# A change to a kernel

A Trainium2 kernel in raw Bass. Each change is traced through the code before it is run; then its result is given, and at the end why.

## The inputs

From the reference program:

~~~python
D_MODEL = 1024
BATCH = 1
SEQ = 512
DEPTH = 2
DEC_BATCH = 1
DEC_SEQ = 256
PAST_LEN = 128
GRID_W = 64
N_BRANCH = 3
BRANCH_WIDTH = D_MODEL // 2
ROPE_THETA = 10000.0
EPS = 1e-6
NEG = -1e30
A_QK_DIM = 64
A_V_DIM = 2 * A_QK_DIM
A_HEADS = BRANCH_WIDTH // A_V_DIM
A_QK_WIDTH = 2 * A_HEADS * A_QK_DIM
Q_BLOCK = 128
B_HEAD_DIM = 64
B_HEADS = BRANCH_WIDTH // B_HEAD_DIM
NA_KH = 8
NA_KW = 16
C_GROUPS = ((128, 1), (512, 4), (2048, 16))
C_HEAD_DIM = 128
C_HEADS_PER_GROUP = BRANCH_WIDTH // C_HEAD_DIM
C_HEADS = len(C_GROUPS) * C_HEADS_PER_GROUP
C_QKV_WIDTH = C_HEADS * C_HEAD_DIM
C_QBLOCK = 64
COL_A_Q = 0
COL_A_K = COL_A_Q + A_QK_WIDTH
COL_A_V = COL_A_K + A_QK_WIDTH
COL_B_Q = COL_A_V + BRANCH_WIDTH
COL_B_K = COL_B_Q + BRANCH_WIDTH
COL_B_V = COL_B_K + BRANCH_WIDTH
COL_C_Q = COL_B_V + BRANCH_WIDTH
COL_C_K = COL_C_Q + C_QKV_WIDTH
COL_C_V = COL_C_K + C_QKV_WIDTH
COL_Z = COL_C_V + C_QKV_WIDTH
COL_G = COL_Z + N_BRANCH * BRANCH_WIDTH
def setup_inputs(seed: int = 0) -> dict:
    key = jax.random.key(seed)
    ks = jax.random.split(key, 22)
    f32 = jnp.float32
    def nrm(k, shape, s):
        return jax.random.normal(k, shape, f32) * s
    def gain(k, shape):
        return 1.0 + 0.02 * jax.random.normal(k, shape, f32)
    return {
        'x_prompt': nrm(ks[0], (BATCH, SEQ, D_MODEL), 1.0),
        'x_sample': nrm(ks[1], (DEC_BATCH, DEC_SEQ, D_MODEL), 1.0),
        'c_prompt': nrm(ks[2], (BATCH, D_MODEL), 1.0),
        'c_sample': nrm(ks[3], (DEC_BATCH, D_MODEL), 1.0),
        'ln_g': gain(ks[4], (DEPTH, D_MODEL)),
        'w_ada': nrm(ks[5], (DEPTH, D_MODEL, 3 * D_MODEL), D_MODEL ** -0.5),
        'b_ada': nrm(ks[6], (DEPTH, 3 * D_MODEL), 0.02),
        'w_in': nrm(ks[7], (DEPTH, D_MODEL, IN_WIDTH), D_MODEL ** -0.5),
        'qn_a': gain(ks[8], (DEPTH, A_QK_DIM)),
        'kn_a': gain(ks[9], (DEPTH, A_QK_DIM)),
        'lam_q1': nrm(ks[10], (DEPTH, A_QK_DIM), 0.1),
        'lam_k1': nrm(ks[11], (DEPTH, A_QK_DIM), 0.1),
        'lam_q2': nrm(ks[12], (DEPTH, A_QK_DIM), 0.1),
        'lam_k2': nrm(ks[13], (DEPTH, A_QK_DIM), 0.1),
        'subln_a': gain(ks[14], (DEPTH, A_V_DIM)),
        'qn_b': gain(ks[15], (DEPTH, B_HEAD_DIM)),
        'kn_b': gain(ks[16], (DEPTH, B_HEAD_DIM)),
        'rpb_b': nrm(ks[17], (DEPTH, B_HEADS, 2 * NA_KH - 1, 2 * NA_KW - 1), 0.1),
        'qn_c': gain(ks[18], (DEPTH, C_HEAD_DIM)),
        'kn_c': gain(ks[19], (DEPTH, C_HEAD_DIM)),
        'w_br': nrm(ks[20], (DEPTH, N_BRANCH, BRANCH_WIDTH, D_MODEL), BRANCH_WIDTH ** -0.5),
        'w_out': nrm(ks[21], (DEPTH, D_MODEL, D_MODEL), D_MODEL ** -0.5),
    }
def setup_inputs(seed=0):
    import zlib
    import numpy as np
    out = dict(_drawn_inputs(seed))
    spreads = {}
    factors = {'ln_g': 6.128,
     'qn_a': 8.0,
     'kn_a': 8.0,
     'lam_q1': 8.0,
     'lam_k1': 8.0,
     'lam_q2': 16.746,
     'lam_k2': 4.44,
     'subln_a': 8.0,
     'qn_b': 8.0,
     'kn_b': 8.0,
     'rpb_b': 8.0,
     'qn_c': 8.0,
     'kn_c': 8.0}
    for name, (base, spread) in spreads.items():
        noise = np.random.default_rng([zlib.crc32(name.encode()), seed]).standard_normal(out[name].shape)
        drawn = base * np.exp(spread * noise) if base else spread * noise
        out[name] = __import__('jax').numpy.asarray(drawn.astype(out[name].dtype))
    for name, factor in factors.items():
        out[name] = (out[name] * factor).astype(out[name].dtype)
    return out
~~~

## The kernel

This version passes the check below. Parts that the changes do not touch are left out, as marked.

~~~python
from contextlib import ExitStack
import math
import numpy as np
import concourse.bass as bass
from concourse import mybir
F32 = mybir.dt.float32
F32R = mybir.dt.float32r
BF16 = mybir.dt.bfloat16
U16 = mybir.dt.uint16
ALU = mybir.AluOpType
ACT = mybir.ActivationFunctionType
AX = mybir.AxisListType
P = 128
D = 1024
DEPTH = 2
SEQ, DEC = 512, 256
TOK = SEQ + DEC
KC = D // P
BW = D // 2
HK = BW // P
# ... lines 21 to 29 left out
HEADS = 4
NG = dict(A=1, B=1, C=3)
SEGS = dict(A=4, B=4, C=2)
PIECE = 1536
RING = 4
ADA = 3 * P
ADA_GROUPS = (8, 3)
# ... lines 37 to 42 left out
RPB_PAD = 64
RPB_HEAD = (2 * NA_KH - 1) * (2 * NA_KW - 1)
RPB_ALL = RPB_HEAD + 2 * RPB_PAD
RP = 7 * 31 + 64 + 3
RS = 3 * 31 + 64 + 2
def layer_units(l):
    out, ada = [], [("a", l, e) for e in range(ADA_GROUPS[l])]
# ... lines 50 to 56 stand in the diff
        for n in range(16):
            out.extend((("g", l, kind, n), ("b", l, kind, n)))
# ... lines 59 to 65 stand in the diff
    for h in range(HEADS):
        for g in range(3):
# ... lines 68 to 76 stand in the diff
LAYER_UNITS = [layer_units(l) for l in range(DEPTH)]
UNITS = [u for units in LAYER_UNITS for u in units]
AT = {u: n for n, u in enumerate(UNITS)}
def opened(u):
    if u[0] == "q":
        _, l, kind, h, g, t = u
        if g == 0 and kind in "AB" and h > 0:
# ... lines 84 to 98 stand in the diff
AT_TILE = {a: n for n, a in enumerate(OPENED)}
ATT_AT = {a: n for n, a in enumerate(ATT)}
assert len(ATT) == len(set(ATT)) == DEPTH * 3 * HEADS * TILES
# ... lines 102 to 111 stand in the diff
def pieces_of(u):
    if u[0] == "q":
# ... lines 114 to 121 stand in the diff
    for _p in pieces_of(_u):
        FIRST_USE.setdefault(_p, _n)
        LAST_USE[_p] = _n
# ... lines 125 to 132 left out
def split_slots():
    out, before = {}, 0
    for n, p in enumerate(PIECES):
# ... lines 136 to 138 left out
        before = max(before, min(free + 3, FIRST_USE[p] - 2), 0)
# ... lines 140 to 144 left out
class Tally:
    def __init__(self, sem, events, unit=1):
        self.sem, self.unit = sem, unit
        self.order = list(events)
        self.value = {e: unit * (n + 1) for n, e in enumerate(self.order)}
        self.told = 0
    def at(self, event):
        return self.sem, self.value[event]
    def inc(self, event):
        assert self.order[self.told] == event, (self.order[self.told], event)
        self.told += 1
        return self.sem, self.unit
def build(nc, x_in, c_in, w, w_mod, w_first, rows, cols, ada_first, rpb, ident_in, rope_a, rope_c, mask_c, mask_s, mask_b, lam_c, y):
    ctx = ExitStack()
    with ctx:
        place = [16512]
        t_at = {}
        def sb(name, shape, dt=F32, offset=None):
            size = int(np.prod(shape[1:])) * (2 if dt == U16 else 4)
            at = place[0] if offset is None else offset
            t = nc.alloc_sbuf_tensor_at(name, shape, dt, offset=at)
            if offset is None:
                place[0] += -(-size // 32) * 32
            t_at[name] = at
            return t
# ... lines 170 to 175 left out
        for b in range(RING):
            w_hi.append(sb(f"w_hi{b}", [P, PIECE], F32R))
            w_lo.append(sb(f"w_lo{b}", [P, PIECE], F32R))
            w_raw.append(sb(f"w_raw{b}", [P, PIECE], F32, t_at[f"w_lo{b}"]))
            w_ada.append(sb(f"w_ada{b}", [P, KC, ADA], F32, t_at[f"w_hi{b}"]))
        merged = sb("merged", [P, KC, TOK])
        yz_hi = sb("yz_hi", [P, HK, TOK], F32R)
        yz_lo = sb("yz_lo", [P, HK, TOK], F32R)
# ... lines 184 to 190 stand in the diff
        rstd_all = sb("rstd_all", [P, TOK], F32, slot2)
        sq_sum = sb("sq_sum", [P, TOK], F32, slot2 + 4 * TOK)
        rel_p = sb("rel_p", [P, 2, RP], F32, slot2)
        rel_s = sb("rel_s", [P, 2, RS], F32, slot2 + 4 * 2 * 288)
        bias = [sb(f"bias{b}", [P, 2, 512], F32, slot2 + 4 * (2 * (288 + 160) + 1024 * b)) for b in range(2)]
        assert 2 * (288 + 160) + 2048 <= 3 * TOK + 9 * P
        probs = [sb(f"probs{b}", [P, 1024]) for b in range(2)]
        sig = sb("sig", [P, 2, 512], F32, t_at["probs0"])
# ... lines 199 to 208 left out
        ident = sb("ident", [P, P])
# ... lines 210 to 218 left out
        lamc = sb("lam_c_sb", [P, DEPTH + 1, 2])
        c_t = sb("c_t", [P, KC, 2])
# ... lines 221 to 227 stand in the diff
        lam_prod = sb("lam_prod", [P, 2, 64], F32, t_at["probs1"])
        sub_gain = sb("sub_gain", [P, 1])
        eps = sb("eps", [P, 1])
# ... lines 231 to 244 left out
        ps_proj = pt("ps_proj", 2)
# ... lines 246 to 248 left out
        ps_tr = pt("ps_tr", 1)
        def sem(name):
            return ctx.enter_context(nc.semaphore(name))
        def tally(name, events, unit=1):
            return Tally(sem(name), events, unit)
        layers = range(DEPTH)
# ... lines 255 to 260 left out
        consts_in = sem("consts_in")
        ones_set = sem("ones_set")
        silu_step = sem("silu_step")
        c_ready = sem("c_ready")
        x_loaded = sem("x_loaded")
        c_loaded = sem("c_loaded")
        first_in = [sem(f"first_in{i}") for i in range(4)]
        first_done = tally("first_done", range(4))
        first_copied = tally("first_copied", range(4))
# ... lines 270 to 276 stand in the diff
        w_in = [tally(f"w_in{b}", [p for p in PIECES if SLOT_OF[p] == b], unit=16) for b in range(RING)]
        w_hi_ready = tally("w_hi_ready", SPLIT_ORDER)
        w_lo_ready = tally("w_lo_ready", SPLIT_ORDER)
        mod_raw = tally("mod_raw", adas)
        mod_summed = tally("mod_summed", adas)
        sq_all = tally("sq_all", halves)
        sq_added = tally("sq_added", [(l, n) for l in layers for n in range(2, 14)])
# ... lines 284 to 290 left out
        lam_exp = tally("lam_exp", layers)
        lam_ready = tally("lam_ready", layers)
        xn_ready = tally("xn_ready", [(l, seg, k) for l in layers for seg in range(3) for k in BY_DVE])
        pool_xn_ready = tally("pool_xn_ready", [(l, seg, k) for l in layers for seg in range(3) for k in BY_POOL])
        h_ready = tally("h_ready", [(l, seg, k) for l in layers for seg in range(3) for k in BY_POOL])
        pool_lo_ready = tally("pool_lo_ready", [(l, seg, k) for l in layers for seg in range(3) for k in BY_POOL])
        hi_ready = tally("hi_ready", [(l, seg, k) for l in layers for seg in range(3) for k in range(KC)])
# ... lines 298 to 304 stand in the diff
        ssq_ready = tally("ssq_ready", items)
        ln_ready = tally("ln_ready", items)
# ... lines 307 to 313 left out
        turned_out = tally("turned_out", TURNED)
# ... lines 315 to 322 left out
        bias_ready = tally("bias_ready", [a for a in ATT if a[1] == "B"])
# ... lines 324 to 334 left out
        part_ready = tally("part_ready", [u for u in UNITS if u[0] == "b" and u[2] != "A"])
        def group_of(t):
            return 0 if t < GROUPS[0][1] else 1
        ROPE = dict(A=(cos_a, 32), C=(cos_c, 64))
        def bank_of(u):
# ... lines 340 to 346 stand in the diff
            g0, n, keys = GROUPS[group_of(t)]
            if kind == "A":
                return [(b * P, 0, g0 + b, slice(0, P), slice(0, P)) for b in range(n)]
            if kind == "B":
                return [(m * 512 + b * P, 0, g0 + b, slice(64 * m, 64 * m + 64), slice(64 * m, 64 * m + 64))
                        for m in range(2) for b in range(n)]
            return ([(b * P, 0, g0 + b, slice(0, P), slice(0, P)) for b in range(n)]
# ... lines 354 to 361 stand in the diff
            for i in range(4):
                sp.dma_start(first_ada[i][:], w_first[i]).then_inc(first_in[i], 16)
            for p in PIECES:
                b = SLOT_OF[p]
                if BEFORE_IN_SLOT[p]:
                    sp.wait_ge(*proj_ready.at(UNITS[LAST_USE[BEFORE_IN_SLOT[p]]]))
# ... lines 368 to 372 left out
        def _(pool):
# ... lines 374 to 378 left out
                pool.tensor_tensor(w_lo[b][:, 0:n], w_raw[b][:, 0:n], w_hi[b][:, 0:n].bitcast(F32),
                                   ALU.subtract).then_inc(*w_lo_ready.inc(p))
# ... lines 381 to 387 stand in the diff
                grp = group_of(t)
                table, off, rws = (rel_p, RP - 1 - (3 - t), 8) if grp == 0 else (rel_s, RS - 1 - (2 - 2 * (t - 4)), 4)
                for m in range(2):
                    v = table[:, m, :]
                    win = bass.AP(v.tensor, v.offset + off, [v.ap[0], [-1, 4], [-31, rws], [-4, 16]])
                    mk = mb[:, t, :]
                    mk = bass.AP(mk.tensor, mk.offset, [mk.ap[0], [16, 4], [0, rws], [1, 16]])
                    out = bias[n % 2][:, m, 0:64 * rws].rearrange("p (r k c) -> p r k c", r=4, k=rws)
                    op = pool.tensor_tensor(out, win, mk, ALU.add)
                op.then_inc(*bias_ready.inc(a))
# ... lines 398 to 420 left out
        def _(pe):
            def project(u, out, sta, mov, chunks, between):
                for k in range(chunks):
                    for n, (s, m) in enumerate(((0, 0), (0, 1), (1, 0))):
                        op = pe.matmul(out, sta[s](k), mov[m](k), start=(k == 0 and n == 0),
                                       stop=(k == chunks - 1 and n == 2))
# ... lines 427 to 438 stand in the diff
                    pe.wait_ge(*act_read.at(before))
            def first_modulation():
                for i in range(4):
                    pe.wait_ge(first_in[i], 16)
                    bank = (ps_score if i < 2 else ps_proj)[0:2, (i % 2) * 512:(i % 2) * 512 + 512]
                    for k in range(KC):
                        op = pe.matmul(bank, c_silu[:, k, :], first_ada[i][:, k, :], start=k == 0, stop=k == KC - 1)
# ... lines 446 to 460 left out
            def scores(a):
                l, kind, h, t = a
                g0, n, keys = GROUPS[group_of(t)]
                last = ("q", l, kind, h, 2, t) if kind == "C" else ("q", l, kind, h, 0, g0 + n - 1)
                pe.wait_ge(*turned_out.at(("t", last)))
                if ATT_AT[a]:
                    before = ATT[ATT_AT[a] - 1]
                    pe.wait_ge(*(exp_ready if before[1] == "A" else ntop_ready).at(before))
                if kind == "C":
                    for g in range(3):
                        lo, m = (0, keys) if g == 0 else (keys + (g - 1) * P, P)
                        kk = qkv[h % 2][:, 1, g0 * P:g0 * P + keys] if g == 0 else tile_of("C", h, g, 1, t)
                        op = pe.matmul(ps_score[:, lo:lo + m], tile_of("C", h, g, 0, t), kk, start=True, stop=True)
                else:
                    for m in range(2):
                        rows_ = slice(64 * m, 64 * m + 64)
                        op = pe.matmul(ps_score[:, 512 * m:512 * m + keys], qkv[h % 2][rows_, 0, t * P:(t + 1) * P],
                                       qkv[h % 2][rows_, 1, g0 * P:g0 * P + keys], start=True, stop=True)
                op.then_inc(*score_ready.inc(a))
            def turn_probs(a):
                kind, t = a[1], a[3]
                pe.wait_ge(*(weight_ready if kind == "A" else exp_ready).at(a))
                if ATT_AT[a]:
                    before = ATT[ATT_AT[a] - 1]
                    pe.wait_ge(*pt_act.at(before))
                    if before in pt_dve.value:
                        pe.wait_ge(*pt_dve.at(before))
# ... lines 488 to 490 left out
            def values(a):
                l, kind, h, t = a
                pe.wait_ge(*pt_act.at(a))
                if a in pt_dve.value:
                    pe.wait_ge(*pt_dve.at(a))
                if ATT_AT[a]:
                    pe.wait_ge(*y_ready.at(ATT[ATT_AT[a] - 1]))
                blk = blocks(kind, t)
                for n, (_, g, vt, vc, oc) in enumerate(blk):
                    first = n == 0 or (kind == "B" and n == len(blk) // 2)
                    last = n == len(blk) - 1 or (kind == "B" and n == len(blk) // 2 - 1)
                    op = pe.matmul(ps_pv[:, oc], probs_t[:, n * P:(n + 1) * P], tile_of(kind, h, g, 2, vt)[:, vc],
                                   start=first, stop=last)
                op.then_inc(*pv_ready.inc(a))
            def turn_y(a):
                if TURNED_BEFORE[("y", a)]:
                    pe.wait_ge(*turned_out.at(TURNED_BEFORE[("y", a)]))
                pe.wait_ge(*y_ready.at(a))
                pe.transpose(ps_tr[:, 0:P], y_tok[:], ident[:]).then_inc(*turned_t.inc(("y", a)))
            def turn_unit(u):
                if TURNED_BEFORE[("t", u)]:
                    pe.wait_ge(*turned_out.at(TURNED_BEFORE[("t", u)]))
                if u[0] == "q":
                    pe.wait_ge(*qk_ready.at(u))
                    pe.transpose(ps_tr[:, 0:P], qk[:, 0:P], ident[:])
                    op = pe.transpose(ps_tr[:, P:2 * P], qk[:, P:2 * P], ident[:])
# ... lines 517 to 541 stand in the diff
                bank = bank_of(u)
                if u[0] == "q":
                    _, _, kind, h, g, t = u
                    if t == 0:
                        pe.wait_ge(*w_lo_ready.at(pieces_of(u)[0]))
                    if (kind, h, g) == ("A", 0, 0) and t % 2 == 0:
# ... lines 548 to 553 left out
                    project(u, ps_proj[:, bank:bank + 384], sta, mov, KC, between)
                elif u[0] == "a":
                    b = SLOT_OF[u]
                    pe.wait_ge(*w_in[b].at(u))
                    for k in range(KC):
                        op = pe.matmul(ps_proj[0:2, bank:bank + ADA], c_silu[:, k, :], w_ada[b][:, k, :],
# ... lines 560 to 568 stand in the diff
                    c0, m = COLS[half]
                    b = SLOT_OF[pieces_of(u)[0]]
                    o, chunks = (D, HK) if u[0] == "b" else (0, KC)
# ... lines 572 to 574 left out
                    mov = [lambda k, a=a: a[:, k, c0:c0 + m] for a in ((yz_hi, yz_lo) if u[0] == "b"
                                                                       else (act_hi, act_lo))]
                    if u[0] == "b" and i == 0:
                        pe.wait_ge(*yz_lo_ready.at(("z", l, u[2], 7)))
# ... lines 579 to 590 stand in the diff
        def _(act):
            def load_params(l):
                act.dma_start(row[:], rows[l, 0:768].partition_broadcast(P)).then_inc(params_in.sem, 16)
                act.dma_start(col[:], cols[l]).then_inc(params_in.sem, 16)
            def load_lam(l):
                act.dma_start(row_lam[:], rows[l, 768:1024].partition_broadcast(P)).then_inc(*lam_in.inc(l))
            def high_part(p):
                b, n = SLOT_OF[p], WIDTH[p[0]]
                act.wait_ge(*w_in[b].at(p))
                act.activation(w_hi[b][:, 0:n], w_raw[b][:, 0:n], ACT.Copy).then_inc(*w_hi_ready.inc(p))
            def squares(l, n):
# ... lines 602 to 605 left out
                dst = sq_sum[:, c0:c0 + m] if n < 2 else sq_new[half][:, 0:m]
                act.activation(dst, merged[:, n // 2, c0:c0 + m], ACT.Square).then_inc(*sq_all.inc((l, n)))
# ... lines 608 to 623 stand in the diff
                    act.activation(rstd_all[:, c0:c0 + n], ps_pt[:, c0:c0 + n], ACT.Ln,
                                   bias=eps[:], scale=1.0 / D).then_inc(*ln_all.inc((l, seg)))
# ... lines 626 to 628 left out
                for seg, (half, c0, n) in enumerate(SEGMENTS):
                    for k in range(KC):
                        x = normed[:, k, c0:c0 + n]
                        if k in BY_POOL:
# ... lines 633 to 636 left out
                            act.activation(act_hi[:, k, c0:c0 + n], x, ACT.Copy).then_inc(*hi_ready.inc((l, seg, k)))
                        else:
                            act.wait_ge(*xn_ready.at((l, seg, k)))
                            act.activation(act_hi[:, k, c0:c0 + n], x, ACT.Identity,
                                           bias=mod[:, k, half:half + 1]).then_inc(*hi_ready.inc((l, seg, k)))
            def turn_out(u):
                act.wait_ge(*turned_t.at(("t", u)))
# ... lines 644 to 650 stand in the diff
                                   ACT.Copy).then_inc(*turned_out.inc(("t", u)))
                else:
                    if AT[u] and u in mod_summed.value and mod_summed.order.index(u):
                        act.wait_ge(*mod_summed.at(mod_summed.order[mod_summed.order.index(u) - 1]))
                    act.activation(mod_new[:], ps_tr[:, 0:6], ACT.Copy).then_inc(*turned_out.inc(("t", u)))
            def turn_out_y(a):
                l, kind, h, t = a
                act.wait_ge(*turned_t.at(("y", a)))
                dst = y_t[:, h, t * P:(t + 1) * P]
                if kind == "A":
                    act.activation(dst, ps_tr[:, 0:P], ACT.Copy, scale=sub_gain[:]).then_inc(*turned_out.inc(("y", a)))
                else:
                    act.activation(dst, ps_tr[:, 0:P], ACT.Copy).then_inc(*turned_out.inc(("y", a)))
            def take(u):
                bank = bank_of(u)
                act.wait_ge(*proj_ready.at(u))
                if u[0] == "q":
                    _, _, kind, h, g, t = u
                    act.activation(square[:], ps_proj[:, bank:bank + 256], ACT.Square).then_inc(*sq_ready.inc(u))
# ... lines 670 to 676 stand in the diff
                    if i >= 2:
                        act.wait_ge(*dve_read.at(("z" if u[0] == "z" else "b", *u[1:3], i - 2)))
                    act.activation(sig[:, i % 2, 0:m], ps_proj[:, bank:bank + m],
                                   ACT.Sigmoid).then_inc(*act_read.inc(u))
            def rstds(u):
                kind = u[2]
                segs = SEGS[kind]
                d = 256 // segs
                act.wait_ge(*ssq_ready.at(u))
                act.activation(rstd_ln[:, 0:segs], ssq[:, 0:segs], ACT.Ln, bias=eps[:],
                               scale=1.0 / d).then_inc(*ln_ready.inc(u))
                act.wait_ge(*ln_ready.at(u))
                act.activation(rstd[:, 0:segs], rstd_ln[:, 0:segs], ACT.Exp,
                               scale=-0.5).then_inc(*rstd_ready.inc(u))
            def copy_probs(a):
# ... lines 692 to 695 left out
                act.activation(probs_t[:, 0:n], ps_pt[:, 0:n], ACT.Copy).then_inc(*pt_act.inc(a))
            def exps(a):
# ... lines 698 to 706 left out
                else:
                    for m in range(2):
                        dst = pr[:, 512 * m:512 * m + keys]
                        src = ps_score[:, 512 * m:512 * m + keys] if kind == "A" else dst
# ... lines 711 to 713 left out
            def y_rstds(a):
                n = ATT_AT[a]
                act.wait_ge(*pv_ready.at(a))
                act.wait_ge(*rden_ready.at(a))
                act.activation(square[:, 0:P], ps_pv[:, 0:P], ACT.Square, scale=rden[:, n % 4, 0:1],
                               accum_out=y_ss[:, 0:1]).then_inc(*y_sq.inc(a))
                act.wait_ge(*y_sq.at(a))
                act.activation(y_ss[:, 1:2], y_ss[:, 0:1], ACT.Ln, bias=eps[:],
                               scale=1.0 / P).then_inc(*y_ln.inc(a))
                act.wait_ge(*y_ln.at(a))
                act.activation(y_ss[:, 2:3], y_ss[:, 1:2], ACT.Exp, scale=-0.5).then_inc(*y_rstd.inc(a))
# ... lines 725 to 734 left out
            def begin_output(l):
                act.wait_ge(*proj_ready.at(("b", l, "C", 15)))
                act.wait_ge(*part_ready.at(("b", l, "C", 15)))
                for k in range(KC):
                    act.activation(act_hi[:, k, :], merged[:, k, :], ACT.Copy).then_inc(*out_hi_ready.inc((l, k)))
# ... lines 740 to 754 left out
            for dst, src in ((c_t, c_in), (lamc, lam_c), (ada_b, ada_first)):
                act.dma_start(dst[:], src).then_inc(c_loaded, 16)
# ... lines 757 to 760 left out
            for dst, src in ((ident, ident_in), (cos_a, rope_a), (cos_c, rope_c), (mc_bits, mask_c),
                             (ms_bits, mask_s), (mb_bits, mask_b)):
                act.dma_start(dst[:], src).then_inc(consts_in, 16)
# ... lines 764 to 767 left out
            act.wait_ge(x_loaded, 16 * KC)
# ... lines 769 to 773 left out
            for i in range(4):
                act.wait_ge(*first_done.at(i))
                act.activation(first_row[0:2, i * 512:(i + 1) * 512],
                               (ps_score if i < 2 else ps_proj)[0:2, (i % 2) * 512:(i % 2) * 512 + 512],
# ... lines 778 to 807 stand in the diff
                    act.wait_ge(*qk_ready.at(("q", l, "C", 3, 2, 5)))
                    act.wait_ge(*mod_summed.at(("a", l, ADA_GROUPS[l] - 1)))
                    load_params(l + 1)
                if u1 is not None and u1[0] == "b" and u[0] == "o":
                    if l + 1 < DEPTH:
                        act.wait_ge(*dve_read.at(u1))
# ... lines 814 to 821 left out
            for b in range(2):
                act.wait_ge(*y_kept[b].at((DEPTH - 1, KC - 2 + b)))
        @block.vector
        def _(dve):
# ... lines 826 to 855 left out
            def scale_gain(l):
# ... lines 857 to 862 left out
                else:
                    dve.wait_ge(*mod_summed.at(("a", l - 1, ADA_GROUPS[l - 1] - 1)))
# ... lines 865 to 894 left out
            def item_begin(u):
                _, _, kind, h, g, t = u
                bank = bank_of(u)
# ... lines 898 to 902 left out
                dve.wait_ge(*act_read.at(u))
                if u != items[0]:
                    dve.wait_ge(*qk_ready.at(items[items.index(u) - 1]))
                dve.tensor_tensor(gained[:], ps_proj[:, bank:bank + 256], gains, ALU.mult).then_inc(*dve_read.inc(u))
# ... lines 907 to 918 left out
            def item_end(u):
# ... lines 920 to 940 left out
                src = turned if kind in ROPE else gained
                r = bass.AP(y3.tensor, y3.offset, [y3.ap[0], [1, segs], [0, d]])
                if u != items[0]:
                    dve.wait_ge(*turned_t.at(("t", items[items.index(u) - 1])))
# ... lines 945 to 950 left out
            def tops(a):
# ... lines 952 to 957 left out
                before = UNITS[AT_TILE[a] - 1]
                if before[0] == "b":
                    dve.wait_ge(*(dve_read if before[2] == "A" else part_ready).at(before))
# ... lines 961 to 964 left out
                elif kind == "B":
                    dve.wait_ge(*bias_ready.at(a))
# ... lines 967 to 988 left out
                src = tp[:, 1:2] if kind == "C" else tp
                dst = ntop[:, n % 4, 0:1] if kind == "C" else ntop[:, n % 4, :]
                dve.tensor_scalar(dst, src, -1.0, None, ALU.mult).then_inc(*ntop_ready.inc(a))
# ... lines 992 to 1014 left out
            def scale_y(a):
                l, kind, h, t = a
                n = ATT_AT[a]
                if n:
                    dve.wait_ge(*turned_t.at(("y", ATT[n - 1])))
                if kind == "A":
                    dve.wait_ge(*y_rstd.at(a))
                    dve.tensor_scalar(y_tok[:], ps_pv[:, 0:P], rden[:, n % 4, 0:1], y_ss[:, 2:3],
                                      ALU.mult, ALU.mult).then_inc(*y_ready.inc(a))
                    return
                dve.wait_ge(*rden_ready.at(a))
                dve.wait_ge(*pv_ready.at(a))
                if kind == "B":
                    rd = rden[:, n % 4, :]
                    rd = bass.AP(rd.tensor, rd.offset, [rd.ap[0], [1, 2], [0, 64]])
                    dve.tensor_tensor(y_tok[:].rearrange("p (m d) -> p m d", m=2),
                                      ps_pv[:, 0:P].rearrange("p (m d) -> p m d", m=2), rd, ALU.mult
                                      ).then_inc(*y_ready.inc(a))
                else:
                    dve.tensor_scalar(y_tok[:], ps_pv[:, 0:P], rden[:, n % 4, 0:1], None,
                                      ALU.mult).then_inc(*y_ready.inc(a))
            def modulate(u):
                _, l, e = u
                s0 = 3 * e if l == 0 else FIRST + 3 * e
                n = 2 * min(3, 24 - s0)
                dve.wait_ge(*turned_out.at(("t", u)))
                dve.tensor_tensor(mod[:].rearrange("p f g -> p (f g)")[:, 2 * s0:2 * s0 + n], mod_new[:, 0:n],
                                  col[:, COL_ADA + 2 * s0:COL_ADA + 2 * s0 + n], ALU.add).then_inc(*mod_summed.inc(u))
            def gate(u):
                i = u[3]
                bank = bank_of(u)
                c0, m = COLS[i % 2]
                dve.wait_ge(*act_read.at(u))
                if i >= 2:
# ... lines 1049 to 1056 stand in the diff
            def gated_low(u):
                i = u[3]
                c0, m = COLS[i % 2]
                dve.wait_ge(*yz_hi_ready.at(u))
                dve.tensor_tensor(yz_lo[:, i // 2, c0:c0 + m], prod[:, i % 2, 0:m],
                                  yz_hi[:, i // 2, c0:c0 + m].bitcast(F32), ALU.subtract).then_inc(*yz_lo_ready.inc(u))
            def merge(u):
                _, l, kind, i = u
                bank = bank_of(u)
                c0, m = COLS[i % 2]
                out = merged[:, i // 2, c0:c0 + m]
                dve.wait_ge(*act_read.at(("g", *u[1:])))
                dve.wait_ge(*proj_ready.at(u))
                if kind == "A":
                    if i == 0 and l > 0:
                        for b in range(2):
                            dve.wait_ge(*y_kept[b].at((l - 1, KC - 2 + b)))
# ... lines 1074 to 1082 left out
            def begin_output(l):
# ... lines 1084 to 1087 left out
                dve.wait_ge(*out_lo_ready.at((l, KC - 1)))
# ... lines 1089 to 1091 left out
            def finish_output(u):
                _, l, i = u
                f, half = i // 2, i % 2
                bank = bank_of(u)
# ... lines 1096 to 1098 left out
                if i == 0:
                    dve.wait_ge(*mod_summed.at(("a", l, ADA_GROUPS[l] - 1)))
                dve.wait_ge(*proj_ready.at(u))
                dve.scalar_tensor_tensor(out=merged[:, f, c0:c0 + m], in0=ps_proj[:, bank:bank + m],
                                         scalar=mod[:, 16 + f, half:half + 1], in1=x_old[f % 2][:, c0:c0 + m],
# ... lines 1104 to 1107 left out
            for n in range(2, 14):
                add_squares(0, n)
# ... lines 1110 to 1138 stand in the diff
                    finish_output(u1)
                if u == LAYER_UNITS[l][-1]:
# ... lines 1141 to 1174 left out
def _ada_groups(w_ada):
# ... lines 1176 to 1181 left out
    first = np.stack([_strip(w_ada[0], 512 * i, 512) for i in range(4)])
# ... lines 1183 to 1193 left out
def _weights(w_in, w_br, w_out):
# ... lines 1195 to 1197 left out
    for p, at in STORED.items():
        l = p[1]
        if p[0] == "q":
# ... lines 1201 to 1203 left out
            part = np.concatenate([_strip(w_in[l], x)[:, 4 * half:4 * half + 4] for x in c], axis=2).reshape(P, PIECE)
        elif p[0] == "z":
            part = _strip(w_in[l], z0 + "ABC".index(p[2]) * BW + p[3] * P).reshape(P, D)
        elif p[0] == "m":
            b = "ABC".index(p[2])
            part = np.concatenate([_strip(w_in[l], g0 + b * D + p[3] * P).reshape(P, D),
                                   _strip(w_br[l, b], p[3] * P).reshape(P, BW)], axis=1)
        else:
            part = _strip(w_out[l], p[2] * P).reshape(P, D)
        w[at, :, :part.shape[1]] = part
    return w
def kernel(x_prompt, x_sample, c_prompt, c_sample, ln_g, w_ada, b_ada, w_in, qn_a, kn_a, lam_q1, lam_k1, lam_q2,
# ... lines 1216 to 1230 left out
    rpb = np.pad(npy(rpb_b).reshape(DEPTH, 8, RPB_HEAD), ((0, 0), (0, 0), (RPB_PAD, RPB_PAD)))[:, :, ::-1]
# ... lines 1232 to 1254 left out
~~~

## The check

Each version is built for the chip and then run in the instruction-level simulator with its race detector on. The run must end, and the outputs must be finite and agree with the reference within bounds. A version can fail by a data race, a semaphore race, a deadlock, NaN or inf, wrong values, a read of memory that it has not written, or a refusal by the build. The simulator fills memory that was never written with NaN and refuses most reads of bytes that still belong to an earlier tile.

## Change 1, to the kernel above

~~~diff
--- before.py
+++ after.py
@@ -50,7 +50,7 @@
     def head(kind, h, g=0, middle=False):
         for t in range(TILES):
             out.append(("q", l, kind, h, g, t))
-            if t == 1 and middle and len(ada) > (4 if kind == "A" else 3):
+            if t == 1 and middle and len(ada) > 3:
                 out.append(ada.pop(0))
     def gates_and_merge(kind):
         out.extend(("z", l, kind, n) for n in range(8))
@@ -59,7 +59,6 @@
     for h in range(HEADS):
         head("A", h, middle=h > 0)
     head("B", 0)
-    out.append(ada.pop(0))
     gates_and_merge("A")
     for h in range(1, HEADS):
         head("B", h, middle=True)
@@ -68,9 +67,8 @@
             head("C", h, g)
             if (h, g) == (0, 1):
                 gates_and_merge("B")
-    for n in range(3):
-        out.append(ada.pop(0) if ada else ("n", l, n))
-    assert not ada
+    assert len(ada) == 3
+    out.extend(ada)
     gates_and_merge("C")
     out.extend(("o", l, n) for n in range(16))
     return out
@@ -84,15 +82,14 @@
             return (l, kind, h - 1, t)
         if g == 0 and kind in "BC" and h == 0:
             return (l, "A" if kind == "B" else "B", 3, t)
-        if kind == "C" and g == 2 and t >= 2:
-            return (l, "C", h, t - 2)
-        if kind == "C" and g == 0 and h > 0 and t < 2:
-            return (l, "C", h - 1, 4 + t)
-    if u[0] in "an":
-        n = AT[u]
-        last = AT[("q", u[1], "C", 3, 2, 5)]
-        if 0 < n - last <= 2:
-            return (u[1], "C", 3, 3 + n - last)
+        if kind == "C" and g == 2 and t >= 3:
+            return (l, "C", h, t - 3)
+        if kind == "C" and g == 0 and h > 0 and t < 3:
+            return (l, "C", h - 1, 3 + t)
+    if u[0] == "a":
+        n = AT[u] - AT[("q", u[1], "C", 3, 2, 5)]
+        if n > 0:
+            return (u[1], "C", 3, 2 + n)
     return None
 OPENED = [opened(u) for u in UNITS]
 ATT = [a for a in OPENED if a is not None]
@@ -102,10 +99,10 @@
 def turned_events():
     out = []
     for n, u in enumerate(UNITS):
-        if n >= 2 and OPENED[n - 2] is not None:
-            out.append(("y", OPENED[n - 2]))
-        if n >= 1 and UNITS[n - 1][0] in "qa":
-            out.append(("t", UNITS[n - 1]))
+        if n >= 2 and UNITS[n - 2][0] in "qa":
+            out.append(("t", UNITS[n - 2]))
+        if n >= 3 and OPENED[n - 3] is not None:
+            out.append(("y", OPENED[n - 3]))
     return out
 TURNED = turned_events()
 TURNED_BEFORE = {e: (TURNED[n - 1] if n else None) for n, e in enumerate(TURNED)}
@@ -114,8 +111,6 @@
         return [("q", *u[1:5], half) for half in range(2)]
     if u[0] == "a":
         return [u]
-    if u[0] == "n":
-        return []
     return [({"g": "m", "b": "m"}.get(u[0], u[0]), *u[1:-1], u[-1] // 2)]
 FIRST_USE, LAST_USE = {}, {}
 for _n, _u in enumerate(UNITS):
@@ -184,7 +179,8 @@
         y_t = sb("y_t", [P, HK, TOK], F32, t_at["yz_lo"])
         first_ada.append(sb("first_ada3", [P, KC, 512], F32, t_at["yz_hi"]))
         qkv = [sb(f"qkv{b}", [P, 3, TOK]) for b in range(3)]
-        own = sb("own", [P, 3, 3, P])
+        own_qk = sb("own_qk", [P, 2, 2, P])
+        own_v = sb("own_v", [P, 5, P])
         slot0, slot1, slot2 = (t_at[f"qkv{b}"] for b in range(3))
         x_old = [sb(f"x_old{b}", [P, TOK], F32, slot0 + 4 * TOK * b) for b in range(2)]
         sq_new = [sb(f"sq_new{b}", [P, 512], F32, slot1 + 4 * 512 * b) for b in range(2)]
@@ -221,7 +217,7 @@
         c_silu = sb("c_silu", [P, KC, 2])
         mod = sb("mod", [P, 24, 2])
         ada_b = sb("ada_b", [P, 2 * FIRST])
-        mod_row = sb("mod_row", [P, ADA], F32, t_at["yz_hi"])
+        mod_row = sb("mod_row", [P, 2, ADA], F32, t_at["yz_hi"] + 4 * 3 * TOK)
         mod_new = sb("mod_new", [P, 6])
         gain = sb("gain", [P, KC, 2])
         lam = sb("lam", [P, 4])
@@ -270,7 +266,8 @@
         first_turned = sem("first_turned")
         first_summed = sem("first_summed")
         params_in = tally("params_in", layers, unit=32)
-        rel_in = tally("rel_in", [(l, h) for l in layers for h in range(HEADS)], unit=16 * 6)
+        rel_p_in = tally("rel_p_in", [(l, h) for l in layers for h in range(HEADS)], unit=16 * 2)
+        rel_s_in = tally("rel_s_in", [(l, h) for l in layers for h in range(HEADS)], unit=16 * 4)
         y_kept = [tally(f"y_kept{b}", [(l, f) for l in layers for f in range(b, KC, 2)], unit=16) for b in range(2)]
         x_old_in = [tally(f"x_old_in{b}", [(l, f) for l in layers for f in range(b, KC, 2)], unit=16)
                     for b in range(2)]
@@ -298,7 +295,7 @@
         lo_ready = tally("lo_ready", [(l, seg, k) for l in layers for seg in range(3) for k in BY_DVE])
         out_hi_ready = tally("out_hi_ready", [(l, k) for l in layers for k in range(KC)])
         out_lo_ready = tally("out_lo_ready", [(l, k) for l in layers for k in range(KC)])
-        proj_ready = tally("proj_ready", [u for u in UNITS if u[0] != "n"])
+        proj_ready = tally("proj_ready", UNITS)
         act_read = tally("act_read", [u for u in UNITS if u[0] in "qazg"])
         dve_read = tally("dve_read", [u for u in UNITS if u[0] in "qzbo"])
         sq_ready = tally("sq_ready", items)
@@ -340,7 +337,7 @@
             return (AT[u] % 2) * 512
         def tile_of(kind, h, g, part, t):
             if kind == "C" and g == 2:
-                return own[:, t % 3, part, :]
+                return own_v[:, t % 5, :] if part == 2 else own_qk[:, t % 2, part, :]
             b = 2 if kind == "C" and g == 1 else h % 2
             return qkv[b][:, part, t * P:(t + 1) * P]
         def blocks(kind, t):
@@ -354,8 +351,9 @@
                     + [(keys + (g - 1) * P, g, t, slice(0, P), slice(0, P)) for g in (1, 2)])
         def near(n):
             first = AT[LAYER_UNITS[UNITS[n][1]][0]]
-            return (OPENED[n], OPENED[n - 1] if n - 1 >= first else None, OPENED[n - 2] if n - 2 >= first else None,
-                    UNITS[n - 1] if n - 1 >= first else None, UNITS[n - 2] if n - 2 >= first else None)
+            back = [n - i if n - i >= first else None for i in range(4)]
+            return (*(None if i is None else OPENED[i] for i in back),
+                    *(None if i is None else UNITS[i] for i in back[1:]))
         block = ctx.enter_context(nc.Block())
         @block.sync
         def _(sp):
@@ -381,7 +379,9 @@
             def biases(a):
                 l, _, h, t = a
                 if t == 0:
-                    pool.wait_ge(*rel_in.at((l, h)))
+                    pool.wait_ge(*rel_p_in.at((l, h)))
+                if t == 4:
+                    pool.wait_ge(*rel_s_in.at((l, h)))
                 n = ATT_AT[a]
                 if (l, h, t) not in ((l, 0, 0), (l, 0, 1)):
                     pool.wait_ge(*masked.at(ATT[n - 2]))
@@ -427,12 +427,9 @@
                     between(k)
                 op.then_inc(*proj_ready.inc(u))
             def claim(u):
-                n = AT[u] - 2
-                while n >= 0 and UNITS[n][0] == "n":
-                    n -= 2
-                if n < 0:
+                if AT[u] < 2:
                     return
-                before = UNITS[n]
+                before = UNITS[AT[u] - 2]
                 if before[0] in "qzbo":
                     pe.wait_ge(*dve_read.at(before))
                 elif before[0] in "ag":
@@ -517,25 +514,27 @@
                 else:
                     pe.wait_ge(*act_read.at(u))
                     for s in range(3):
-                        op = pe.transpose(ps_tr[:, 2 * s:2 * s + 2], mod_row[0:2, s * P:(s + 1) * P], ident[0:2, 0:2])
+                        op = pe.transpose(ps_tr[:, 2 * s:2 * s + 2], mod_row[0:2, u[2] % 2, s * P:(s + 1) * P],
+                                          ident[0:2, 0:2])
                 op.then_inc(*turned_t.inc(("t", u)))
             pe.wait_ge(ones_set, 2)
             pe.wait_ge(c_ready, 1)
             first_modulation()
             for n, u in enumerate(UNITS):
                 l = u[1]
-                a0, a1, a2, u1, u2 = near(n)
-                start = u == LAYER_UNITS[l][0]
-                def between(k, chunks=KC):
+                a0, a1, a2, a3, u1, u2, u3 = near(n)
+                def between(k):
                     if k == 1:
-                        if a2 is not None:
-                            turn_y(a2)
+                        if u2 is not None and u2[0] in "qa":
+                            turn_unit(u2)
+                        if a0 is not None:
+                            scores(a0)
                         if a1 is not None:
                             turn_probs(a1)
-                        if a0 is not None:
-                            scores(a0)
-                    if k == min(4, chunks - 1) and a1 is not None:
-                        values(a1)
+                        if a2 is not None:
+                            values(a2)
+                        if a3 is not None:
+                            turn_y(a3)
                     if u[0] == "q" and u[5] == 0 and k == 3:
                         pe.wait_ge(*w_lo_ready.at(pieces_of(u)[1]))
                 claim(u)
@@ -560,9 +559,6 @@
                                        start=k == 0, stop=k == KC - 1)
                         between(k)
                     op.then_inc(*proj_ready.inc(u))
-                elif u[0] == "n":
-                    between(1)
-                    between(4)
                 else:
                     i = u[-1]
                     half = i % 2
@@ -579,12 +575,10 @@
                     if u[0] == "o" and i == 0:
                         pe.wait_ge(*out_lo_ready.at((l, 0)))
                     def and_next(k):
-                        between(k, chunks)
+                        between(k)
                         if u[0] == "o" and i == 0 and k < KC - 1:
                             pe.wait_ge(*out_lo_ready.at((l, k + 1)))
                     project(u, ps_proj[:, bank:bank + m], sta, mov, chunks, and_next)
-                if u1 is not None and u1[0] in "qa":
-                    turn_unit(u1)
                 if u == LAYER_UNITS[l][-1] and l + 1 < DEPTH:
                     mean_squares(l + 1)
         @block.scalar
@@ -608,16 +602,19 @@
             def lambda_exp(l):
                 act.wait_ge(*lam_sums.at(l))
                 act.activation(lam[:, 0:2], lam[:, 0:2], ACT.Exp).then_inc(*lam_exp.inc(l))
-            def load_biases(l, h):
+            rel_base = RPB_ALL - (RPB_PAD + 7 * 31 + 15)
+            def load_prompt_biases(l, h):
                 for m in range(2):
                     src = rpb[l, 2 * h + m]
-                    base = RPB_ALL - (RPB_PAD + 7 * 31 + 15)
-                    act.dma_start(rel_p[:, m, :], bass.AP(src.tensor, src.offset + (base + 3 - RP),
-                                                          [[31, 8], [4, 16], [1, RP]])).then_inc(rel_in.sem, 16)
+                    act.dma_start(rel_p[:, m, :], bass.AP(src.tensor, src.offset + (rel_base + 3 - RP),
+                                                          [[31, 8], [4, 16], [1, RP]])).then_inc(rel_p_in.sem, 16)
+            def load_sample_biases(l, h):
+                for m in range(2):
+                    src = rpb[l, 2 * h + m]
                     for j in range(2):
                         act.dma_start(rel_s[64 * j:64 * j + 64, m, :],
-                                      bass.AP(src.tensor, src.offset + (base + 2 + j - RS),
-                                              [[31, 4], [4, 16], [1, RS]])).then_inc(rel_in.sem, 16)
+                                      bass.AP(src.tensor, src.offset + (rel_base + 2 + j - RS),
+                                              [[31, 4], [4, 16], [1, RS]])).then_inc(rel_s_in.sem, 16)
             def norm(l):
                 for seg, (half, c0, n) in enumerate(SEGMENTS):
                     act.wait_ge(*ms_ready.at((l, half)))
@@ -644,7 +641,7 @@
                 if u[0] == "q":
                     _, _, kind, h, g, t = u
                     if kind == "C" and g == 2:
-                        dst = own[:, t % 3, 0:2, :]
+                        dst = own_qk[:, t % 2, :, :]
                     else:
                         dst = qkv[2 if kind == "C" and g == 1 else h % 2][:, 0:2, t * P:(t + 1) * P]
                     act.activation(dst, ps_tr[:, 0:256].rearrange("p (a b) -> p a b", a=2),
@@ -670,7 +667,7 @@
                     act.activation(tile_of(kind, h, g, 2, t), ps_proj[:, bank + 256:bank + 384],
                                    ACT.Copy).then_inc(*act_read.inc(u))
                 elif u[0] == "a":
-                    act.activation(mod_row[0:2, :], ps_proj[0:2, bank:bank + ADA], ACT.Copy).then_inc(*act_read.inc(u))
+                    act.activation(mod_row[0:2, u[2] % 2, :], ps_proj[0:2, bank:bank + ADA], ACT.Copy).then_inc(*act_read.inc(u))
                 else:
                     i = u[3]
                     m = COLS[i % 2][1]
@@ -778,30 +775,36 @@
                                ACT.Copy).then_inc(*first_copied.inc(i))
             for n, u in enumerate(UNITS):
                 l = u[1]
-                a0, a1, a2, u1, u2 = near(n)
+                a0, a1, a2, a3, u1, u2, u3 = near(n)
                 if u == LAYER_UNITS[l][0]:
                     norm(l)
                 if u == ("q", l, "A", 3, 0, 0):
-                    load_biases(l, 0)
+                    load_prompt_biases(l, 0)
+                    load_sample_biases(l, 0)
                 if u[0] == "q" and u1 is not None and u1[0] == "b":
                     act.preload_act_table_set("natural_log_exp_and_others")
+                if u1 is not None and u1[0] in "qa":
+                    take(u1)
+                if u1 is not None and u1[0] == "q":
+                    rstds(u1)
                 if u2 is not None and u2[0] in "qa":
                     turn_out(u2)
-                if u1 is not None and u1[0] in "qazg":
-                    take(u1)
-                if a2 is not None:
-                    turn_out_y(a2)
-                if u1 is not None and u1[0] == "q":
-                    rstds(u1)
                 if a1 is not None:
                     copy_probs(a1)
                 if a0 is not None:
                     exps(a0)
+                    if a0[1] == "B" and a0[3] == 3 and a0[2] < 3:
+                        act.wait_ge(*bias_ready.at(a0))
+                        load_prompt_biases(l, a0[2] + 1)
                     if a0[1] == "B" and a0[3] == 5 and a0[2] < 3:
                         act.wait_ge(*bias_ready.at(a0))
-                        load_biases(l, a0[2] + 1)
-                if a1 is not None and a1[1] == "A":
-                    y_rstds(a1)
+                        load_sample_biases(l, a0[2] + 1)
+                if a2 is not None and a2[1] == "A":
+                    y_rstds(a2)
+                if u1 is not None and u1[0] in "zg":
+                    take(u1)
+                if a3 is not None:
+                    turn_out_y(a3)
                 if u1 is not None and u1[0] == "z":
                     gated_high(u1)
                 if u == ("z", l, "C", 2) and l + 1 < DEPTH:
@@ -1049,8 +1052,7 @@
                     dve.wait_ge(*yz_lo_ready.at((*u[:3], i - 2)))
                 dve.tensor_tensor(prod[:, i % 2, 0:m], ps_proj[:, bank:bank + m], sig[:, i % 2, 0:m], ALU.mult
                                   ).then_inc(*dve_read.inc(u))
-                if i == 0:
-                    dve.wait_ge(*turned_out.at(("y", (u[1], u[2], 3, 5))))
+                dve.wait_ge(*turned_out.at(("y", (u[1], u[2], i // 2, 3 if i % 2 == 0 else 5))))
                 dve.wait_ge(*dve_read.at(u))
                 dve.tensor_tensor(prod[:, i % 2, 0:m], prod[:, i % 2, 0:m], y_t[:, i // 2, c0:c0 + m], ALU.mult
                                   ).then_inc(*yz_ready.inc(u))
@@ -1110,29 +1112,27 @@
             scale_gain(0)
             for n, u in enumerate(UNITS):
                 l = u[1]
-                a0, a1, a2, u1, u2 = near(n)
+                a0, a1, a2, a3, u1, u2, u3 = near(n)
                 if u == LAYER_UNITS[l][0]:
                     norm(l)
                 if u1 is not None and u1[0] == "q":
                     item_begin(u1)
+                    item_end(u1)
                 if u1 is not None and u1[0] == "z":
                     gate(u1)
                 if u2 is not None and u2[0] == "z":
                     gated_low(u2)
-                if u2 is not None and u2[0] == "a":
-                    modulate(u2)
                 if u1 is not None and u1[0] == "b":
                     merge(u1)
                 if a1 in wide:
                     copy_probs(a1)
                 if a0 is not None:
                     tops(a0)
-                if u1 is not None and u1[0] == "q":
-                    item_end(u1)
-                if a0 is not None:
                     divisors(a0)
-                if a1 is not None:
-                    scale_y(a1)
+                if a2 is not None:
+                    scale_y(a2)
+                if u3 is not None and u3[0] == "a":
+                    modulate(u3)
                 if u1 is not None and u1[0] == "b" and u[0] == "o":
                     begin_output(l)
                 if u1 is not None and u1[0] == "o":
~~~

### Trace

Step 1, hunks in order.
- `layer_units`: the middle `a` unit is placed when `len(ada) > 3`; the `a` after B head 0 and the `n` units go; `out.extend(ada)` puts the last three `a` before the C gates.
- `opened`: C tiles open three units late (`t - 3`), and the tail `a` units open (C,3,3..5).
- `turned_events`: per unit, first `t` of unit n-2, then `y` of the tile opened at n-3.
- `pieces_of`, `claim`, `proj_ready`: the `n` kind is dropped.
- SBUF: `own` becomes `own_qk` [2,2,P] and `own_v` [5,P]; `mod_row` gets two slots inside `yz_hi`.
- `rel_in` is split into `rel_p_in` (32) and `rel_s_in` (64), with split loads and waits.
- `near` reaches back three units.
- PE: everything now runs in `between` at k == 1, in the order turn_unit(u2), scores(a0), turn_probs(a1), values(a2), turn_y(a3).
- ACT: take(u1), rstds, turn_out(u2), copy_probs, exps, bias loads, y_rstds(a2), take for z/g, turn_out_y(a3).
- `gate` waits for y per half instead of once.
- DVE: item_end moves up; scale_y(a2) is followed by modulate(u3).

Step 2, unit counts. ADA_GROUPS is (8, 3). In layer 0, A heads 1 to 3 pop three (8 to 5), B heads 1 and 2 pop two (5 to 3), and B head 3 finds `3 > 3` false. Three remain: a5, a6, a7. Layer 1 starts with 3, pops none, and keeps a0 to a2. `assert len(ada) == 3` holds in both.

Step 3, `own_qk` and `own_v`. The sizes are 4P + 5P = 9P, as before. Tile t of g=2 has its V taken at unit t+1, its QK turned out at t+2, its score at t+3 and its values at t+5. Is `own_v[0]` overwritten too soon by tile 5? That take is at unit 6 and waits for proj_ready of the unit at 5, whose k=1 stage already held values of tile 0; the TensorE skill page says matmuls complete in program order. Is `own_qk[0]` overwritten by tile 2? Its turn_out on ACT is at unit 4, after `exps` of tile 0 at unit 3, which follows that tile's score. Both are ordered by the printed units.

Step 4, `mod_row`. Offset 4*3*TOK = 9216 bytes into `yz_hi`, size 2*384*4 = 3072, ends exactly at 12288, so it is `yz_hi[:, 3, :]`. Chunk 3 is written by z6 and z7, on ACT at a later unit than turn_out(a7), which waits turned_t. a5 and a7 share slot 1: take(a7) waits proj_ready(a7), and a7's matmuls contain turn_unit(a5) at k=1. No overlap there.

Step 5, bias tables. Prompt tiles are t 0 to 3, so reloading `rel_p` after bias_ready of t=3 is behind its last reader; `rel_s` reloads after t=5. Two DMAs give 32 and four give 64, matching the units. The Pool waits at t=0 and t=4 cover the first reads.

Step 6, `y_t` shares bytes with `yz_lo`. `gate` for z_i waits for y of head i//2, tile 3 or 5, which is the last tile of the 512- or 256-column half. `gated_low` writes only that half, after it was read. A's z7 needs y of (A,3,5), opened at q B,0,5 and turned three units later, at z2. The order suffices.

Step 7, steady state over q units at unit n. scale_y(a2) waits turned_t of y(a3), from PE turn_y(a3) in the same unit. That waits turned_out of t(u2), from ACT turn_out(u2) in the same unit. For a `q`, turn_out waits turned_t, already given by PE earlier in unit n; the preceding rstds needs ssq from item_begin, which DVE runs first. No return to DVE after scale_y, so q units proceed. Does the same hold when u2 is an `a`?

Step 8, the tail of layer 0. Let a7 be unit N, so a5 = N-2, a6 = N-1, z0 = N+1. `opened` gives a5 -> (C,3,3), a6 -> (C,3,4), a7 -> (C,3,5). At unit N+1: a1 = (C,3,5), a2 = (C,3,4), a3 = (C,3,3), u2 = a6, u3 = a5.

DVE at N+1 reaches `scale_y(a2)` for (C,3,4), whose first line is `dve.wait_ge(*turned_t.at(("y", ATT[n - 1])))`, that is y of (C,3,3). Only afterwards comes `if u3 is not None and u3[0] == "a": modulate(u3)`, which is modulate(a5), the sole printed increment `mod_summed.inc(u)` for a5.

PE turns y of (C,3,3) in unit N+1 by turn_y(a3). `turn_y` first waits `turned_out.at(TURNED_BEFORE[("y", a)])`. `turned_events` at N+1 appends ("t", a6), then ("y", (C,3,3)), so PE waits until ACT has turned out a6.

ACT turns out a6 by turn_out(u2) at N+1. Its `else` branch waits `mod_summed.at(mod_summed.order[mod_summed.order.index(u) - 1])`. The predecessor of a6 is a5: the `adas` definition is left out, but `Tally.inc` asserts that order equals the order of the modulate calls, which follows UNITS.

Step 9, is there any escape? modulate(a5) cannot come earlier: u3 is a5 only at N+1, and DVE runs its program in order. The cycle is: DVE scale_y (C,3,4) -> PE turn_y (C,3,3) -> ACT turn_out(a6) -> mod_summed(a5) -> DVE modulate(a5), behind scale_y. Semaphore values cannot be met by another event, since each tally counts in order and a5's increment is the missing one. No schedule breaks it.

Step 10, earlier `a` units. The five middle ones are a head apart. For one at m, turn_out at m+2 waits for the previous `a`, modulated long ago, so they pass and the stall comes first at the end of layer 0's C heads.

Step 11, weighing. Placements, slots, bias semaphores and y waits close in what is printed. The three consecutive `a` units share one `mod_new`, and its guard meets the new late modulate behind scale_y. That four-edge wait is certain on every run, and no earlier race was found. The forecast is a deadlock at the unit z0 of branch C in layer 0.

Verdict before the run: it deadlocks (chance of passing: 3 in 100).

### Result

The version deadlocked.

~~~text
DeadlockException: Deadlock detected!
simulate(): machine quiescent with 18 timeline(s) still parked — deadlock:
  core 0 I-19628: parked on SemWait { wait: SyncWait { sync_type: semaphore, id: 128, ant_name: Some("mod_summed"), wait_mode: sem_ge_imm, wait_value: Some(6), wait_reg: None }, receive_overhead_ns: 8 }
  core 0 I-26027: parked on SemWait { wait: SyncWait { sync_type: semaphore, id: 160, ant_name: Some("turned_t"), wait_mode: sem_ge_imm, wait_value: Some(197), wait_reg: None }, receive_overhead_ns: 11 }
  core 0 I-292: parked on SemWait { wait: SyncWait { sync_type: semaphore, id: 148, ant_name: Some("proj_ready"), wait_mode: sem_ge_imm, wait_value: Some(210), wait_reg: None }, receive_overhead_ns: 0 }
  core 0 I-741: parked on SemWait { wait: SyncWait { sync_type: semaphore, id: 125, ant_name: Some("w_hi_ready"), wait_mode: sem_ge_imm, wait_value: Some(66), wait_reg: None }, receive_overhead_ns: 35 }
[cut]
~~~

## Trying a fix

Steps 8 and 9 found it: `mod_summed` at 6 is a5's increment, and `turned_t` at 197 recounts as y of (C,3,3). Moving `modulate` only above `scale_y` would leave `gate` of z0 waiting behind `turn_out` of a7, which needs a6's `modulate`; it must precede both.

~~~diff
--- before.py
+++ after.py
@@ -1116,4 +1116,6 @@
                 if u == LAYER_UNITS[l][0]:
                     norm(l)
+                if u3 is not None and u3[0] == "a":
+                    modulate(u3)
                 if u1 is not None and u1[0] == "q":
                     item_begin(u1)
@@ -1132,6 +1134,4 @@
                 if a2 is not None:
                     scale_y(a2)
-                if u3 is not None and u3[0] == "a":
-                    modulate(u3)
                 if u1 is not None and u1[0] == "b" and u[0] == "o":
                     begin_output(l)
~~~

`modulate(u3)` needs only the turn-out that ACT issues one unit earlier, so at the head of a DVE unit it waits on nothing from that unit. ACT can then turn out a6 and a7, PE can turn y, and `gate` of z0 gets its `act_read`. No count or space changes. The remaining risk is a race or a wrong value in the tail of branch C, the output units or layer 1, which the deadlock hid. Chance of passing: 85 in 100.

The patched version passed the check.

The run confirms that `modulate(u3)` at the head of the DVE unit ends the deadlock and that no fault behind it shows in the check; the patched version was not run on a chip. The patch cures the fault and keeps every part of the change except the late place of `modulate`. No run tested the smaller move above `scale_y` alone. A second slot for `mod_new`, with its guard one `a` further back, is another place to mend.

## Why change 1 failed

The rule comes from the code: each engine's stream is in order, so a wait must not stand ahead of the increment that the awaited chain needs.

The earlier kernel also had consecutive tail `a` units under the same guard on `mod_new`. There `modulate(u2)` ran a unit sooner, ahead of `scale_y`, and `turned_events` put the y before the `t`.

A chip would hang too; the Trainium skill's page on hangs names unsatisfiable semaphore waits as a usual cause.

The trace in hindsight. The forecast was right, and for the real cause. The trace looked only at `scale_y` in the first gate unit of C; that `gate` of z0 would stall one unit later behind a late `modulate` was left for the try to find.

Step 10 is loose: "The five middle ones are a head apart" misses that 52 units lie between the third and the fourth (4 of A head 3, 6 of B head 0, 40 gate units, 2 of B head 1). Its conclusion stands, since each predecessor is modulated long before.

Step 8 leaned on the left-out `adas` definition through the assert in `Tally.inc`; the wait value 6 agrees. The deadlocked run did not test the slots and waits closed in steps 3 to 6 beyond the stall; the patched version ran through them and passed.

To carry over. When a change delays a consumer by a unit or reorders turns through a shared tile, list for consecutive units, also where their kind changes, each engine's waits in program order, and check that no wait precedes, on its own engine, the increment that the awaited chain needs.
